# A change to a kernel

A Trainium2 kernel in raw Bass. Each change is traced through the code before it is run; then its result is given, and at the end why.

## The inputs

From the reference program:

~~~python
D_MODEL = 1024
BATCH = 1
SEQ = 512
DEPTH = 4
N_MIXERS = 3
N_NSA = (DEPTH + 2) // 3
N_SGU = (DEPTH + 1) // 3
N_POOL = DEPTH // 3
RMS_EPS = 1e-6
LN_EPS = 1e-5
NEG_INF = -1e30
FORCE_SCORE = 1e9
NSA_HEADS = 16
NSA_KV_GROUPS = 4
NSA_HPG = NSA_HEADS // NSA_KV_GROUPS
NSA_HEAD_DIM = D_MODEL // NSA_HEADS
CMP_BLOCK = 32
CMP_STRIDE = 16
CMP_HIDDEN = 4 * NSA_HEAD_DIM
SEL_BLOCK = 64
SEL_TOPN = 16
WINDOW = 512
NSA_QBLOCK = 64
NSA_IN = NSA_HEADS * NSA_HEAD_DIM + 6 * NSA_KV_GROUPS * NSA_HEAD_DIM + 3 * NSA_HEADS
ROPE_THETA = 500000.0
ROPE_DIM = NSA_HEAD_DIM // 4
SGU_GROUPS = 8
SGU_WIDTH = D_MODEL
SGU_GROUP_DIM = SGU_WIDTH // SGU_GROUPS
SGU_CHUNK = 128
POOL_WINDOWS = (2, 4, 8, 16)
POOL_GROUPS = len(POOL_WINDOWS)
POOL_WIDTH = D_MODEL
POOL_GROUP_DIM = POOL_WIDTH // POOL_GROUPS
FFN_HIDDEN = -(-8 * D_MODEL // (3 * 256)) * 256
kernel_name = 'hybrid_nsa_gmlp_pool_swiglu_trunk'
~~~

The reference program's inputs, by name, type and shape:

~~~text
x: float32 [1, 512, 1024]
positions: int32 [1, 512]
mix_norm: float32 [4, 1024]
ffn_norm: float32 [4, 1024]
final_norm: float32 [1024]
nsa_w_in: float32 [2, 1024, 2608]
nsa_cmp_pos_k: float32 [2, 32, 64]
nsa_cmp_k_w1: float32 [2, 2048, 256]
nsa_cmp_k_w2: float32 [2, 256, 64]
nsa_cmp_pos_v: float32 [2, 32, 64]
nsa_cmp_v_w1: float32 [2, 2048, 256]
nsa_cmp_v_w2: float32 [2, 256, 64]
nsa_w_out: float32 [2, 1024, 1024]
sgu_w_in: float32 [1, 1024, 2048]
sgu_ln_g: float32 [1, 1024]
sgu_ln_b: float32 [1, 1024]
sgu_w_s: float32 [1, 8, 128, 128]
sgu_b_s: float32 [1, 8, 128]
sgu_w_out: float32 [1, 1024, 1024]
pool_w_in: float32 [1, 1024, 1024]
pool_w_grp: float32 [1, 4, 256, 256]
pool_scale: float32 [1, 1024]
pool_w_out: float32 [1, 1024, 1024]
ffn_w_gate_up: float32 [4, 1024, 5632]
ffn_w_down: float32 [4, 2816, 1024]
~~~

## The kernel

This version passes the check below. Parts that the changes do not touch are left out, as marked.

~~~python
from contextlib import ExitStack
import numpy as np
import concourse.bass as bass
from concourse import mybir
F32 = mybir.dt.float32
F32R = mybir.dt.float32r
BF16 = mybir.dt.bfloat16
I32 = mybir.dt.int32
ALU = mybir.AluOpType
ACT = mybir.ActivationFunctionType
AX = mybir.AxisListType
P = 128
S = 512
D = 1024
MT = D // P
TT = S // P
HEADS, GROUPS, DH = 16, 4, 64
NCMP = 32
HIDDEN_TILES = 22
PARTS = (8, 8, 6)
BW = 1024
RING = 4
RAW = 2
AHEAD = RING - 1
KCW = S + 16
POOL_PAD = 16
RMS_EPS, LN_EPS, NEG = 1e-6, 1e-5, -1e30
ROPE_THETA, ROPE_DIM = 500000.0, 16
# ... lines 29 to 31 left out
(KC, VC, KS, KWIN, W1K, W1V, W2, Q, GATE, V, NSA_OUT) = (0, 2, 4, 6, 8, 12, 16, 17, 25, 26, 30)
SGU_V, SGU_WS, SGU_U, SGU_OUT = 0, 8, 9, 17
# ... lines 34 to 38 left out
PAR = {}
# ... lines 40 to 44 left out
PAR_COLS = _at
CON = {"ident": 0, "swap": 128, "causal": 256, "tril": 384, "cmask": 512, "end": 512 + TT * P}
CON_COLS = CON["end"]
class Plan:
    def __init__(self, mixers):
        self.mixers = mixers
        self.mix, self.ffn, self.nsa = [], [], []
        b = a = 0
        for kind, _ in mixers:
# ... lines 54 to 59 left out
        self.blocks = b
# ... lines 61 to 66 left out
        up = self.ffn[l] + sum(2 * n + MT for n in PARTS[:p])
        return up, up + 2 * PARTS[p]
# ... lines 69 to 78 stand in the diff
    out = []
    for i in range(ITEMS):
        n = HEADS_PER_PACK[i % TT]
        out += [(i, 0, 1)] + [(i, r, n) for r in range(1, 9, n)]
# ... lines 83 to 89 stand in the diff
def rank(p):
    return sum(1 for k in range(p + 1) if BY_DVE[k] == BY_DVE[p])
# ... lines 92 to 99 stand in the diff
    with ctx:
        home = {}
# ... lines 102 to 105 left out
        def over(name, shape, base, at):
            return nc.alloc_sbuf_tensor_at(name, shape, F32, offset=home[base] + 4 * at)
        def sem(name):
            return ctx.enter_context(nc.semaphore(name))
        x = sb("x", [P, MT, S], F32)
        xs_hi = sb("xs_hi", [P, MT, S], F32R)
        xs_lo = sb("xs_lo", [P, MT, S], F32R)
        raw = sb("raw", [P, RAW, BW], F32)
        w_hi = sb("w_hi", [P, RING, BW], F32R)
        w_lo = sb("w_lo", [P, RING, BW], F32R)
        hid_hi = sb("hid_hi", [P, MT, S], F32R)
        hid_lo = sb("hid_lo", [P, MT, S], F32R)
        mix_hi = sb("mix_hi", [P, MT, S], F32R)
# ... lines 119 to 124 left out
        work2 = sb("work2", [P, 2, S], F32)
        rope = sb("rope", [P, 2, S], F32)
        sm_hi = sb("sm_hi", [P, GROUPS, 4 * DH], F32R)
        sm_lo = sb("sm_lo", [P, GROUPS, 4 * DH], F32R)
        par = sb("par", [P, PAR_COLS], F32)
        ident = sb("ident", [P, P], F32)
        tril = sb("tril", [P, P], BF16)
        ones = sb("ones", [P, P], F32R)
        swap = sb("swap", [P, P], F32R)
        ident_b = sb("ident_b", [P, P], BF16)
        causal_b = sb("causal_b", [P, P], BF16)
# ... lines 136 to 139 left out
        nmax = sb("nmax", [P, 4, 4], F32)
# ... lines 141 to 148 left out
        bank = [ctx.enter_context(nc.psum_tensor(f"bank{i}", [P, S], F32)) for i in range(4)]
        pair = ctx.enter_context(nc.psum_tensor("bank45", [P, 2, S], F32))
# ... lines 151 to 158 stand in the diff
        vbd = [vstat[:, 0:4 * VW], vstat[:, 4 * VW:8 * VW], vbd2[:, :], vbd3[:, :]]
        key_hi = hid_hi[:, :, :].rearrange("p (r g) t -> p r g t", r=2)
        key_lo = hid_lo[:, :, :].rearrange("p (r g) t -> p r g t", r=2)
# ... lines 162 to 164 left out
        qf = big[:, 0:MT * S].rearrange("p (m t) -> p m t", m=MT)
        sgu_v = big[:, 0:TT * D].rearrange("p (t c) -> p t c", t=TT)
        sq_hi = sm_hi[:, 0:2, :].rearrange("p a b -> p (a b)")
        sq_lo = sm_lo[:, 0:2, :].rearrange("p a b -> p (a b)")
# ... lines 169 to 180 stand in the diff
            return ap.bitcast(F32)
        def tile(t, m):
# ... lines 183 to 187 left out
        raw_full = [sem(f"raw_full{i}") for i in range(RAW)]
        par_full, con_full, pos_full, x_full, bs_full = (sem(n) for n in (
            "par_full", "con_full", "pos_full", "x_full", "bs_full"))
        out_done = sem("out_done")
        w_hi_ready, w_lo_ready = sem("w_hi_ready"), sem("w_lo_ready")
        block_done = sem("block_done")
        taken = sem("taken")
        xs_hi_ready, xs_lo_ready = sem("xs_hi_ready"), sem("xs_lo_ready")
        sq_step = sem("sq_step")
        sq_hi_ready, sq_lo_ready = sem("sq_hi_ready"), sem("sq_lo_ready")
        norm_sum, var_ready, std_ready, norm_step = (sem(n) for n in (
            "norm_sum", "var_ready", "std_ready", "norm_step"))
# ... lines 200 to 204 left out
        rq_hi_ready, rq_lo_ready, swapped, rot_b, rotated = (sem(n) for n in (
# ... lines 206 to 208 left out
        cm_full, cm_hi_ready, cm_lo_ready = sem("cm_full"), sem("cm_hi_ready"), sem("cm_lo_ready")
        ch_full, ch_hi_ready = sem("ch_full"), sem("ch_hi_ready")
        kcmp_hi, vcmp_full = sem("kcmp_hi"), sem("vcmp_full")
        vbd_zero, vbd_ready, val_ones = sem("vbd_zero"), sem("vbd_ready"), sem("val_ones")
        gate_turned, gate_ready, gate_masked = sem("gate_turned"), sem("gate_ready"), sem("gate_masked")
        q_hi_ready, q_lo_ready = sem("q_hi_ready"), sem("q_lo_ready")
        score_ready, max_ready, cmax_ready, prob_ready = (sem(n) for n in (
            "score_ready", "max_ready", "cmax_ready", "prob_ready"))
        prob_t, pt_act, pt_dve, pv_done = sem("prob_t"), sem("pt_act"), sem("pt_dve"), sem("pv_done")
# ... lines 218 to 225 stand in the diff
        pool_step, d_full, d_hi, d_lo, y_hi, y_lo, z_pad = (sem(n) for n in (
            "pool_step", "d_full", "d_hi", "d_lo", "y_hi", "y_lo", "z_pad"))
        y_out = sem("y_out")
        def wait_copied(eng, a, p):
            if p >= 0:
                eng.wait_ge(pt_dve if BY_DVE[p] else pt_act,
                            a * (DVE_PACKS if BY_DVE[p] else ACT_PACKS) + rank(p))
        norm_of_mixer = lambda l: 2 * l
        norm_of_ffn = lambda l: 2 * l + 1
        def wait_past(eng, sem_, value):
            if not (type(value) is int and value <= 0):
                eng.wait_ge(sem_, value)
# ... lines 238 to 299 left out
            def attention(l, a):
                for i in range(ITEMS):
                    e = ITEMS * a + i
                    gp.wait_ge(cs_scaled, e + 1)
                    wait_past(gp, osum_t, e)
                    nc.gpsimd.tensor_tensor(osum, branch[:, 0, :], branch[:, 1, :], ALU.add).then_inc(cs_added, 1)
                    gp.wait_ge(w_scaled, e + 1)
                    gp.wait_ge(cs_added, e + 1)
                    nc.gpsimd.tensor_tensor(osum, osum, branch[:, 2, :], ALU.add).then_inc(osum_ready, 1)
# ... lines 309 to 318 left out
        def _(act):
# ... lines 320 to 327 left out
            def split_after(b, slot):
                split(b + AHEAD, (slot + AHEAD) % RING)
# ... lines 330 to 332 left out
            def sum_split(n):
                act.wait_ge(sq_step, (2 * MT - 1) * (n + 1))
                nc.scalar.activation(sq_hi, work[:, 0, :], ACT.Copy).then_inc(sq_hi_ready, 1)
            def root(n):
                act.wait_ge(var_ready, 2 * (n + 1))
                nc.scalar.activation(rstat[:, :], vstat[:, :], ACT.Sqrt).then_inc(std_ready, 1)
            def out_projection(l):
                n, b0 = norm_of_ffn(l), plan.out_block(l)
                s0 = b0 % RING
                with act.Fori(0, MT // RING) as i:
                    for k in range(RING):
                        split_after(i * RING + (b0 + k), (s0 + k) % RING)
                        xs_high(n, i * RING + k)
# ... lines 346 to 384 left out
            def nsa(l, a):
# ... lines 386 to 451 left out
                for j in range(4):
                    if j == 3:
# ... lines 454 to 532 stand in the diff
                    nc.scalar.activation(mix_hi[:, m, :], tmp[:, 3, :], ACT.Copy).then_inc(mix_hi_ready, 1)
                out_projection(l)
# ... lines 535 to 584 left out
        def _(dve):
# ... lines 586 to 590 left out
            def split_after(b, slot):
                split(b + AHEAD, (slot + AHEAD) % RING)
# ... lines 593 to 597 left out
            def sum_split(n):
                dve.wait_ge(sq_hi_ready, n + 1)
                nc.vector.tensor_tensor(sq_lo, work[:, 0, :], f32(sq_hi), ALU.subtract).then_inc(sq_lo_ready, 1)
# ... lines 601 to 611 left out
            def norm(n):
                dve.wait_ge(norm_sum, n + 1)
                nc.vector.tensor_scalar(vstat[:, 0:S], bank[4][:, :], 1.0 / D, RMS_EPS, ALU.mult, ALU.add
                                        ).then_inc(var_ready, 1)
                nc.vector.tensor_scalar(vstat[:, S:S + 2 * TT], bank[5][:, 0:2 * TT], 1.0 / D, RMS_EPS, ALU.mult,
                                        ALU.add).then_inc(var_ready, 1)
                dve.wait_ge(std_ready, n + 1)
                both = work[:, :, :].rearrange("p a b -> p (a b)")[:, 0:S + 2 * TT]
                rsqrt_steps(vstat[:, :], rstat[:, :], both, norm_step, 5 * n)
# ... lines 621 to 623 left out
            def out_projection(l):
                n, b0 = norm_of_ffn(l), plan.out_block(l)
                s0 = b0 % RING
                with dve.Fori(0, MT // RING) as i:
                    for k in range(RING):
                        b, slot, m = i * RING + (b0 + k), (s0 + k) % RING, i * RING + k
                        split_after(b, slot)
                        add_residual(m, b, slot)
                        dve.wait_ge(taken, b + 1)
                        xs_low(n, m, m + MT * n)
# ... lines 634 to 679 left out
            def nsa(l, a):
# ... lines 681 to 780 left out
                split_after(b, slot)
                dve.wait_ge(block_done, b + 1)
# ... lines 783 to 794 stand in the diff
                                        ).then_inc(gate_masked, 1)
# ... lines 796 to 839 stand in the diff
                    dve.wait_ge(den_step, 4 * (i0 + i) + 2)
                    wait_past(dve, cs_added, i0 + i)
                    nc.vector.tensor_tensor(
                        branch[:, 0:2, :].rearrange("p c (j v) -> p c j v", v=DH), o[:, :, :, 0:DH],
                        d.unsqueeze(3).broadcast_to([P, 2, 4, DH]), ALU.mult).then_inc(cs_scaled, 1)
                def normalize_w(i):
# ... lines 846 to 852 stand in the diff
                    dve.wait_ge(den_step, 4 * (i0 + i) + 4)
                    wait_past(dve, osum_ready, i0 + i)
                    nc.vector.tensor_tensor(
                        branch[:, 2, :].rearrange("p (j v) -> p j v", v=DH), o[:, :, 0:DH],
                        d.unsqueeze(2).broadcast_to([P, 4, DH]), ALU.mult).then_inc(w_scaled, 1)
                def out_low(i):
                    g, t = i // TT, i % TT
                    tiles = (slice(None), slice(2 * g, 2 * g + 2), bass.ts(t, P))
# ... lines 861 to 895 stand in the diff
                split_after(B + SGU_WS, (B + SGU_WS) % RING)
                dve.wait_ge(taken, B + 8)
                for t in range(TT):
                    nc.vector.bn_aggr(mv[:, t, :], bnst[:, t, :, :].rearrange("p a b -> p (a b)")).then_inc(ln_step, 1)
                dve.wait_ge(ln_step, TT)
                nc.vector.tensor_scalar(lstd[:, 0, :], mv[:, :, 1], LN_EPS, None, ALU.add).then_inc(ln_var, 1)
                dve.wait_ge(ln_std, 1)
                rsqrt_steps(lstd[:, 0, :], lstd[:, 1, :], lstd[:, 2, :], ln_step, TT)
# ... lines 904 to 915 stand in the diff
                        out=bias_t[:, bass.ts(g, P)], in0=bank[4 + g // 4][:, bass.ts(g % 4, P)],
                        scalar=col("ln_b", g), in1=bs_t[:, bass.ts(g, P)], op0=ALU.mult, op1=ALU.add
# ... lines 918 to 925 stand in the diff
                    dve.wait_ge(taken, B + SGU_U)
                    nc.vector.scalar_tensor_tensor(
# ... lines 928 to 930 left out
                        op0=ALU.mult, op1=ALU.add).then_inc(sv_ready, 1)
                    dve.wait_ge(sv_ready, m + 1)
# ... lines 933 to 1035 left out
        def _(pe):
            def mm(out_, w, v, start, stop):
                return nc.tensor.matmul(out_, w, v, start=start, stop=stop)
            def mm3(out_, w, v, start, stop):
                mm(out_, w[0], v[0], start, False)
                mm(out_, w[0], v[1], False, False)
                return mm(out_, w[1], v[0], False, stop)
            def wslot(slot, at, n=P):
                return w_hi[:, slot, at:at + n], w_lo[:, slot, at:at + n]
            def open_block(b):
# ... lines 1046 to 1054 stand in the diff
                last.then_inc(block_done, 1)
            xs = lambda k: (xs_hi[:, k, :], xs_lo[:, k, :])
            hid = lambda k: (hid_hi[:, k, :], hid_lo[:, k, :])
            mix = lambda k: (mix_hi[:, k, :], mix_lo[:, k, :])
            def norm(n):
                pe.wait_ge(sq_lo_ready, n + 1)
                if n == 0:
                    pe.wait_ge(ones_ready, 1)
                mm(bank[4][:, :], ones[:, :], sq_hi, True, False)
                mm(bank[4][:, :], ones[:, :], sq_lo, False, True)
                for t in range(TT):
# ... lines 1066 to 1077 stand in the diff
                    up, down = plan.part_block(l, p)
                    s0 = up % RING
                    t0 = HIDDEN_TILES * l + 8 * p
                    first = 0
                    if p == 0:
# ... lines 1083 to 1086 left out
                        first = 1
# ... lines 1088 to 1095 left out
            def swap_rows(rho):
                pe.wait_ge(rq_lo_ready, rho + 1)
                if not (type(rho) is int and rho == 0):
# ... lines 1099 to 1114 stand in the diff
                B = plan.mix[l]
# ... lines 1116 to 1142 left out
                for q in range(2):
                    last = mm3(bank[6][:, 0:DH], (ch_hi[:, 2 + q, :], ch_lo[:, 2 + q, :]),
                               wslot(slot, 2 * P + q * DH, DH), q == 0, q == 1)
                last.then_inc(block_done, 1)
                with pe.Fori(0, 2) as i:
                    for k in range(RING):
                        project(i * RING + (B + Q + k), (B + Q + k) % RING, MT, xs)
                        if k:
                            swap_rows(i * RING + (14 * a + 6 + k - 1))
# ... lines 1152 to 1221 stand in the diff
                    pe.wait_ge(osum_ready, i0 + i + 1)
                    wait_past(pe, o_lo_ready, i0 + i)
# ... lines 1224 to 1266 stand in the diff
                n = norm_of_mixer(l)
# ... lines 1268 to 1302 left out
def _tiles(w, nk=MT):
# ... lines 1304 to 1339 left out
        both = np.stack([gate, lin], axis=1)
# ... lines 1341 to 1350 left out
    def put(name, v, at=0):
# ... lines 1352 to 1365 left out
    half = ROPE_DIM // 2
# ... lines 1367 to 1378 left out
    half = ROPE_DIM // 2
# ... lines 1380 to 1394 left out
    plan = Plan(mixers)
# ... lines 1396 to 1411 left out
~~~

## The check

Each version is built for the chip and then run in the instruction-level simulator with its race detector on. The run must end, and the outputs must be finite and agree with the reference within bounds. A version can fail by a data race, a semaphore race, a deadlock, NaN or inf, wrong values, a read of memory that it has not written, or a refusal by the build. The simulator fills memory that was never written with NaN and refuses most reads of bytes that still belong to an earlier tile. The race detector takes semaphore waits and drains, with what follows from them, as order. Queue order serves between TensorE's matmuls and transposes, except in the row-tile case below; on another engine it does not order a compute instruction's write after an earlier compute instruction's read, whatever the distance. It also counts as data races, when nothing orders them, two engines on one PSUM bank and 32-partition quadrant, reads included; two matmuls from different row tiles of one tiling mode into one bank and quadrant; and two Pool instructions in which different Q7 cores both read or both write the same 16 partitions, the cores being counted from each operand's start partition. A wait on an engine's compute instruction covers its earlier compute instructions. Most reads of SBUF or PSUM bytes last written under another tensor's name are refused, padding included.

## Change 1, to the kernel above

~~~diff
--- before.py
+++ after.py
@@ -69,10 +69,6 @@
     def norm_blocks(self, n):
         return self.out_block(n // 2) if n % 2 else self.part_block(n // 2 - 1, 2)[1]
 ITEMS = GROUPS * TT
-UNITS = 9 * ITEMS
-TURN, MULT = 3, 5
-POST_CS, POST_W, SUM_T, OUT_T = 10, 14, 17, 18
-LAST = 9 * (ITEMS - 1) + OUT_T + 1
 HEADS_PER_PACK = (4, 2, 1, 1)
 VW = DH + 1
 def packs_of_layer():
@@ -83,7 +79,13 @@
     return out
 PACKS = packs_of_layer()
 NPACKS = len(PACKS)
-PACK_OF = {9 * i + r + q: (p, q, q == n - 1) for p, (i, r, n) in enumerate(PACKS) for q in range(n)}
+FIRST = [next(p for p, k in enumerate(PACKS) if k[0] == i) for i in range(ITEMS)]
+LAST_S = [max(p for p, k in enumerate(PACKS) if k[0] == i and k[1] <= 4) for i in range(ITEMS)]
+LAST_W = [max(p for p, k in enumerate(PACKS) if k[0] == i) for i in range(ITEMS)]
+TURN, MULT = 2, 3
+SCALE, SUM_T, OUT_T = MULT + 1, MULT + 3, MULT + 4
+Q_HI = 5
+STEPS = NPACKS + OUT_T
 BY_DVE = [r >= 5 for _, r, _ in PACKS]
 DVE_PACKS = sum(BY_DVE)
 ACT_PACKS = NPACKS - DVE_PACKS
@@ -92,8 +94,8 @@
 def pack_width(p):
     i, r, n = PACKS[p]
     return P if r == 0 else n * P * (i % TT + 1)
-def packs_through(i, r):
-    return PACK_OF[9 * i + r][0] + 1
+def items_at(s, marks, lag):
+    return [i for i in range(ITEMS) if marks[i] + lag == s]
 def build(nc, x_in, positions, stream, params, consts, b_s, out, mixers=MIXERS):
     plan = Plan(mixers)
     ctx = ExitStack()
@@ -151,8 +153,8 @@
         bank += [pair[:, 0, :], pair[:, 1, :]]
         bank += [ctx.enter_context(nc.psum_tensor(f"bank{i}", [P, S], F32)) for i in (6, 7)]
         tmp = tmp_all[:, 0:4 * S].rearrange("p (k t) -> p k t", k=4)
-        q_st = xs_hi[:, 0:4, :]
-        q_by_half = q_st.rearrange("p (jj h) t -> p h jj t", h=2)
+        q_home = [mix_hi[:, 4:8, :], mix_hi[:, 4:8, :], xs_hi[:, 0:4, :], xs_hi[:, 0:4, :]]
+        q_by_half = [q.rearrange("p (jj h) t -> p h jj t", h=2) for q in q_home]
         val = tmp_all[:, :].rearrange("p (t b c) -> p t b c", t=TT, c=VW)
         prob, pt = attn[:, 0:4, :], attn[:, 4:8, :]
         osum = branch[:, 3, :]
@@ -169,12 +171,9 @@
         ch_hi = sm_hi[:, 2:4, :].rearrange("p a (b n) -> p (a b) n", b=2)
         ch_lo = sm_lo[:, 2:4, :].rearrange("p a (b n) -> p (a b) n", b=2)
         vc_f = tmp[:, 3, 0:VW]
-        ws_hi = sm_hi[:, :, :].rearrange("p a b -> p (a b)")
-        ws_lo = sm_lo[:, :, :].rearrange("p a b -> p (a b)")
+        ws = over("ws", [P, 8 * P], "hid_hi", 0)
         bias_t = work[:, :, :].rearrange("p a b -> p (a b)")
         bs_t = work2[:, :, :].rearrange("p a b -> p (a b)")
-        v_hi = hid_hi[:, :, :].rearrange("p m t -> p (m t)").rearrange("p (t c) -> p t c", t=TT)
-        v_lo = hid_lo[:, :, :].rearrange("p m t -> p (m t)").rearrange("p (t c) -> p t c", t=TT)
         con = big[:, 0:CON_COLS]
         rrow, rcol = rstat[:, 0:S], rstat[:, S:S + 2 * TT].rearrange("p (t c) -> p t c", c=2)
         def f32(ap):
@@ -218,8 +217,8 @@
         den_step, cs_scaled, w_scaled, cs_added, osum_ready = (sem(n) for n in (
             "den_step", "cs_scaled", "w_scaled", "cs_added", "osum_ready"))
         osum_t, o_hi_ready, o_lo_ready = sem("osum_t"), sem("o_hi_ready"), sem("o_lo_ready")
-        v_gelu, ln_step, ln_var, ln_std, vn_ready, vn_hi, vn_lo = (sem(n) for n in (
-            "v_gelu", "ln_step", "ln_var", "ln_std", "vn_ready", "vn_hi", "vn_lo"))
+        v_gelu, ln_step, ln_var, ln_std, vn_ready, row_sums = (sem(n) for n in (
+            "v_gelu", "ln_step", "ln_var", "ln_std", "vn_ready", "row_sums"))
         ws_masked, bias_ready, u_gelu, mixed, sv_ready, mix_full, mix_hi_ready, mix_lo_ready = (
             sem(n) for n in ("ws_masked", "bias_ready", "u_gelu", "mixed", "sv_ready", "mix_full",
                              "mix_hi_ready", "mix_lo_ready"))
@@ -454,79 +453,79 @@
                         act.wait_ge(gate_turned, a + 1)
                         for t in range(TT):
                             nc.scalar.activation(gates[:, t, :, :].rearrange("p a b -> p (a b)"),
-                                                 bank[6][:, P * t:P * t + 3 * HEADS], ACT.Sigmoid,
+                                                 bank[(B + V) % RING][:, P * t:P * t + 3 * HEADS], ACT.Sigmoid,
                                                  scale=rcol[:, t, 0:1]).then_inc(gate_ready, 1)
                     split_after(B + V + j, (B + V + j) % RING)
-                act.wait_ge(block_done, B + V + 4)
+                    if j >= 2:
+                        queries_high(a, 2 * (j - 2))
+                        queries_high(a, 2 * (j - 2) + 1)
                 attention(l, a)
                 out_projection(l)
+            def queries_high(a, i):
+                g, t = i // TT, i % TT
+                for h in range(2):
+                    nc.scalar.activation(q_by_half[g][64 * h:64 * h + 64, h, :, bass.ts(t, P)],
+                                         qf[64 * h:64 * h + 64, 2 * g:2 * g + 2, bass.ts(t, P)],
+                                         ACT.Copy, scale=DH ** -0.5).then_inc(q_hi_ready, 1)
             def attention(l, a):
-                u0, i0 = UNITS * a, ITEMS * a
-                def queries_high(i):
-                    g, t = i // TT, i % TT
-                    for h in range(2):
-                        nc.scalar.activation(q_by_half[64 * h:64 * h + 64, h, :, bass.ts(t, P)],
-                                             qf[64 * h:64 * h + 64, 2 * g:2 * g + 2, bass.ts(t, P)],
-                                             ACT.Copy, scale=DH ** -0.5).then_inc(q_hi_ready, 1)
-                def copy_pack(x):
-                    p, _, whole = PACK_OF[x]
-                    if whole and not BY_DVE[p]:
-                        act.wait_ge(prob_t, u0 + x + 1)
-                        wait_past(act, pv_done, NPACKS * a + p - 3)
+                p0, i0 = NPACKS * a, ITEMS * a
+                def copy_pack(p):
+                    if not BY_DVE[p]:
                         w = pack_width(p)
+                        act.wait_ge(prob_t, p0 + p + 1)
+                        wait_past(act, pv_done, p0 + p - 3)
                         nc.scalar.activation(pt[:, p % 4, 0:w], bank[2 + p % 2][:, 0:w], ACT.Copy
                                              ).then_inc(pt_act, 1)
-                def exponents(s):
-                    act.wait_ge(max_ready, u0 + s + 1)
-                    if s % 9 == 0:
-                        nc.scalar.activation(prob[:, s % 4, 0:P], prob[:, s % 4, 0:P], ACT.Exp).then_inc(prob_ready, 1)
+                def exponents(p):
+                    i, r, n = PACKS[p]
+                    act.wait_ge(max_ready, p0 + p + 1)
+                    if r == 0:
+                        nc.scalar.activation(prob[:, p % 4, 0:P], prob[:, p % 4, 0:P], ACT.Exp).then_inc(prob_ready, 1)
                     else:
-                        w = P * (s // 9 % TT + 1)
-                        wait_past(act, prob_t, u0 + s - 3)
-                        nc.scalar.activation(prob[:, s % 4, 0:w], bank[s % 2][:, 0:w], ACT.Exp,
-                                             bias=nmax[:, s % 4, 0:1]).then_inc(prob_ready, 1)
+                        w = P * (i % TT + 1)
+                        wait_past(act, prob_t, p0 + p - 3)
+                        for j in range(n):
+                            last = nc.scalar.activation(prob[:, p % 4, bass.ts(j, w)], bank[p % 2][:, bass.ts(j, w)],
+                                                        ACT.Exp, bias=nmax[:, p % 4, j:j + 1])
+                        last.then_inc(prob_ready, 1)
                 def out_high(i):
                     g, t = i // TT, i % TT
                     act.wait_ge(osum_t, i0 + i + 1)
                     nc.scalar.activation(mix_hi[:, 2 * g:2 * g + 2, bass.ts(t, P)],
                                          bank[7][:, 0:2 * P].rearrange("p (m q) -> p m q", m=2), ACT.Copy
                                          ).then_inc(o_hi_ready, 1)
-                queries_high(0)
-                for s in range(LAST):
-                    if 0 <= s - TURN < UNITS:
+                for s in range(STEPS):
+                    if 0 <= s - TURN < NPACKS:
                         copy_pack(s - TURN)
-                    if s < UNITS:
+                    if s < NPACKS:
                         exponents(s)
-                        if s % 9 == 5 and s // 9 + 1 < ITEMS:
-                            queries_high(s // 9 + 1)
-                    if s >= OUT_T and (s - OUT_T) % 9 == 0:
-                        out_high((s - OUT_T) // 9)
+                    for i in items_at(s, FIRST, -Q_HI):
+                        if i >= TT:
+                            queries_high(a, i)
+                    for i in items_at(s, LAST_W, OUT_T):
+                        out_high(i)
             def sgu(l):
-                B = plan.mix[l]
-                sum_split(norm_of_mixer(l))
+                B, n = plan.mix[l], norm_of_mixer(l)
+                sum_split(n)
                 for half in range(2):
                     for j in range(4):
                         b = B + 4 * half + j
+                        if half == 0 and j == 2:
+                            root(n)
+                            act.dma_start(bs_t, b_s.partition_broadcast(P)).then_inc(bs_full, 16)
                         split_after(b, b % RING)
-                        if half == 0 and j == 0:
-                            root(norm_of_mixer(l))
-                            act.dma_start(bs_t, b_s.partition_broadcast(P)).then_inc(bs_full, 16)
-                            act.wait_ge(norm_step, 5 * (norm_of_mixer(l) + 1))
+                    if half == 0:
+                        act.wait_ge(norm_step, 5 * (n + 1))
                     act.wait_ge(block_done, B + 4 * half + 4)
                     for t in range(TT):
-                        nc.scalar.activation(sgu_v[:, t, bass.ts(half, S)], bank[(B + t) % RING][:, :],
+                        src = bank[4 + t] if half else bank[(B + t) % RING]
+                        nc.scalar.activation(sgu_v[:, t, bass.ts(half, S)], src[:, :],
                                              ACT.Gelu_apprx_tanh, scale=rcol[:, t, 0:1]).then_inc(v_gelu, 1)
                 split_after(B + SGU_WS, (B + SGU_WS) % RING)
                 act.wait_ge(ln_var, 1)
                 nc.scalar.activation(lstd[:, 1, :], lstd[:, 0, :], ACT.Sqrt).then_inc(ln_std, 1)
-                for t in range(TT):
-                    act.wait_ge(vn_ready, t + 1)
-                    nc.scalar.activation(v_hi[:, t, :], sgu_v[:, t, :], ACT.Copy).then_inc(vn_hi, 1)
-                    if t < 3:
-                        split_after(B + SGU_U + t, (B + SGU_U + t) % RING)
                 for m in range(MT):
-                    if m + 3 < MT:
-                        split_after(B + SGU_U + m + 3, (B + SGU_U + m + 3) % RING)
+                    split_after(B + SGU_U + m, (B + SGU_U + m) % RING)
                     act.wait_ge(taken, B + SGU_U + m + 1)
                     nc.scalar.activation(tmp[:, 1, :], tmp[:, 0, :], ACT.Gelu_apprx_tanh).then_inc(u_gelu, 1)
                     act.wait_ge(mix_full, m + 1)
@@ -783,12 +782,15 @@
                 nc.vector.tensor_copy(work2[:, 0, :], bank[slot][:, :]).then_inc(taken, 1)
                 for j in range(4):
                     split_after(B + V + j, (B + V + j) % RING)
+                    if j >= 2:
+                        queries_low(a, 2 * (j - 2))
+                        queries_low(a, 2 * (j - 2) + 1)
                 dve.wait_ge(vbd_ready, 16 * (a + 1))
                 nc.vector.memset(val[:, :, :, DH:VW], 1.0).then_inc(val_ones, 1)
                 dve.wait_ge(block_done, B + V + 4)
                 for t in range(TT):
                     nc.vector.tensor_scalar(val[:, t, :, 0:DH],
-                                            bank[(B + V + t) % RING][:, :].rearrange("p (b c) -> p b c", c=DH),
+                                            bank[4 + t][:, :].rearrange("p (b c) -> p b c", c=DH),
                                             rcol[:, t, 0:1], None, ALU.mult).then_inc(taken, 1)
                 dve.wait_ge(gate_ready, 4 * (a + 1))
                 nc.vector.tensor_scalar(gates[:, 0, 0, :], gates[:, 0, 0, :], col("anyvalid", 0), None, ALU.mult
@@ -796,44 +798,45 @@
                 dve.wait_ge(gate_masked, a + 1)
                 attention(l, a)
                 out_projection(l)
+            def queries_low(a, i):
+                g, t = i // TT, i % TT
+                for h in range(2):
+                    dve.wait_ge(q_hi_ready, 2 * (ITEMS * a + i) + h + 1)
+                    nc.vector.scalar_tensor_tensor(
+                        out=q_by_half[g][64 - 64 * h:128 - 64 * h, h, :, bass.ts(t, P)],
+                        in0=qf[64 * h:64 * h + 64, 2 * g:2 * g + 2, bass.ts(t, P)], scalar=DH ** -0.5,
+                        in1=f32(q_by_half[g][64 * h:64 * h + 64, h, :, bass.ts(t, P)]), op0=ALU.mult,
+                        op1=ALU.subtract).then_inc(q_lo_ready, 1)
             def attention(l, a):
-                u0, i0 = UNITS * a, ITEMS * a
-                def queries_low(i):
-                    g, t = i // TT, i % TT
-                    for h in range(2):
-                        dve.wait_ge(q_hi_ready, 2 * (i0 + i) + h + 1)
-                        nc.vector.scalar_tensor_tensor(
-                            out=q_by_half[64 - 64 * h:128 - 64 * h, h, :, bass.ts(t, P)],
-                            in0=qf[64 * h:64 * h + 64, 2 * g:2 * g + 2, bass.ts(t, P)], scalar=DH ** -0.5,
-                            in1=f32(q_by_half[64 * h:64 * h + 64, h, :, bass.ts(t, P)]), op0=ALU.mult,
-                            op1=ALU.subtract).then_inc(q_lo_ready, 1)
-                def maximum(s):
-                    dve.wait_ge(score_ready, u0 + s + 1)
-                    if s % 9 == 0:
-                        sc = bank[s % 2][:, 0:P].rearrange("p (j n) -> p j n", j=4)
-                        nc.vector.tensor_reduce(nmax[:, s % 4, :], sc, AX.X, ALU.max, negate=True
+                p0, i0 = NPACKS * a, ITEMS * a
+                def maximum(p):
+                    i, r, n = PACKS[p]
+                    dve.wait_ge(score_ready, p0 + p + 1)
+                    if r == 0:
+                        sc = bank[p % 2][:, 0:P].rearrange("p (j n) -> p j n", j=4)
+                        nc.vector.tensor_reduce(nmax[:, p % 4, :], sc, AX.X, ALU.max, negate=True
                                                 ).then_inc(cmax_ready, 1)
-                        dve.wait_ge(cmax_ready, i0 + s // 9 + 1)
-                        wait_past(dve, prob_t, u0 + s - 3)
+                        dve.wait_ge(cmax_ready, i0 + i + 1)
+                        wait_past(dve, prob_t, p0 + p - 3)
                         nc.vector.tensor_tensor(
-                            prob[:, s % 4, 0:P].rearrange("p (j n) -> p j n", j=4), sc,
-                            nmax[:, s % 4, :].unsqueeze(2).broadcast_to([P, 4, NCMP]), ALU.add
+                            prob[:, p % 4, 0:P].rearrange("p (j n) -> p j n", j=4), sc,
+                            nmax[:, p % 4, :].unsqueeze(2).broadcast_to([P, 4, NCMP]), ALU.add
                         ).then_inc(max_ready, 1)
                     else:
-                        nc.vector.tensor_reduce(nmax[:, s % 4, 0:1], bank[s % 2][:, 0:P * (s // 9 % TT + 1)], AX.X,
+                        sc = bank[p % 2][:, 0:pack_width(p)]
+                        nc.vector.tensor_reduce(nmax[:, p % 4, 0:n], sc.rearrange("p (j w) -> p j w", j=n), AX.X,
                                                 ALU.max, negate=True).then_inc(max_ready, 1)
-                def copy_pack(x):
-                    p, _, whole = PACK_OF[x]
-                    if whole and BY_DVE[p]:
-                        dve.wait_ge(prob_t, u0 + x + 1)
-                        wait_past(dve, pv_done, NPACKS * a + p - 3)
+                def copy_pack(p):
+                    if BY_DVE[p]:
                         w = pack_width(p)
+                        dve.wait_ge(prob_t, p0 + p + 1)
+                        wait_past(dve, pv_done, p0 + p - 3)
                         nc.vector.tensor_copy(pt[:, p % 4, 0:w], bank[2 + p % 2][:, 0:w]).then_inc(pt_dve, 1)
                 def normalize_cs(i):
                     g, t = i // TT, i % TT
                     d = rden[:, 0:2, :]
                     o = pair[:, :, 0:4 * VW].rearrange("p c (j v) -> p c j v", v=VW)
-                    dve.wait_ge(pv_done, NPACKS * a + packs_through(i, 4))
+                    dve.wait_ge(pv_done, p0 + LAST_S[i] + 1)
                     nc.vector.reciprocal(d, o[:, :, :, DH]).then_inc(den_step, 1)
                     dve.wait_ge(den_step, 4 * (i0 + i) + 1)
                     nc.vector.tensor_tensor(d, d, gates[:, t, 0:2, 4 * g:4 * g + 4], ALU.mult).then_inc(den_step, 1)
@@ -846,7 +849,7 @@
                     g, t = i // TT, i % TT
                     d = rden[:, 2, :]
                     o = bank[6][:, 0:4 * VW].rearrange("p (j v) -> p j v", v=VW)
-                    dve.wait_ge(pv_done, NPACKS * a + packs_through(i, 8))
+                    dve.wait_ge(pv_done, p0 + LAST_W[i] + 1)
                     nc.vector.reciprocal(d, o[:, :, DH]).then_inc(den_step, 1)
                     dve.wait_ge(den_step, 4 * (i0 + i) + 3)
                     nc.vector.tensor_tensor(d, d, gates[:, t, 2, 4 * g:4 * g + 4], ALU.mult).then_inc(den_step, 1)
@@ -861,35 +864,39 @@
                     dve.wait_ge(o_hi_ready, i0 + i + 1)
                     nc.vector.tensor_tensor(mix_lo[tiles], bank[7][:, 0:2 * P].rearrange("p (m q) -> p m q", m=2),
                                             f32(mix_hi[tiles]), ALU.subtract).then_inc(o_lo_ready, 1)
-                queries_low(0)
-                for s in range(LAST):
-                    if s < UNITS:
+                for s in range(STEPS):
+                    if s < NPACKS:
                         maximum(s)
-                    if 0 <= s - TURN < UNITS:
+                    if 0 <= s - TURN < NPACKS:
                         copy_pack(s - TURN)
-                    if s < UNITS and s % 9 == 5 and s // 9 + 1 < ITEMS:
-                        queries_low(s // 9 + 1)
-                    for at, work_of in ((POST_CS, normalize_cs), (POST_W, normalize_w), (OUT_T, out_low)):
-                        if s >= at and (s - at) % 9 == 0 and (s - at) // 9 < ITEMS:
-                            work_of((s - at) // 9)
+                    for i in items_at(s, FIRST, 1 - Q_HI):
+                        if i >= TT:
+                            queries_low(a, i)
+                    for i in items_at(s, LAST_S, SCALE):
+                        normalize_cs(i)
+                    for i in items_at(s, LAST_W, SCALE):
+                        normalize_w(i)
+                    for i in items_at(s, LAST_W, OUT_T):
+                        out_low(i)
             def sgu(l):
-                B = plan.mix[l]
-                sum_split(norm_of_mixer(l))
+                B, n = plan.mix[l], norm_of_mixer(l)
+                def mask_weights():
+                    b = B + SGU_WS
+                    low = tril[:, :].unsqueeze(1).broadcast_to([P, 8, P])
+                    dve.wait_ge(w_hi_ready, b + 1)
+                    nc.vector.tensor_tensor(ws[:, :].rearrange("p (g t) -> p g t", g=8),
+                                            raw[:, b % RAW, :].rearrange("p (g t) -> p g t", g=8), low, ALU.mult
+                                            ).then_inc(w_lo_ready, 1)
+                sum_split(n)
                 for half in range(2):
                     for j in range(4):
                         b = B + 4 * half + j
-                        split_after(b, b % RING)
-                        if half == 0 and j == 0:
-                            norm(norm_of_mixer(l))
-                    if half:
-                        slot = (B + SGU_WS) % RING
-                        low = tril[:, :].unsqueeze(1).broadcast_to([P, 8, P])
-                        dve.wait_ge(w_lo_ready, B + SGU_WS + 1)
-                        for dst, src in ((ws_hi, w_hi), (ws_lo, w_lo)):
-                            nc.vector.tensor_tensor(
-                                dst.rearrange("p (g t) -> p g t", g=8),
-                                f32(src[:, slot, :]).rearrange("p (g t) -> p g t", g=8), low, ALU.mult
-                            ).then_inc(ws_masked, 1)
+                        if half == 0 and j == 2:
+                            norm(n)
+                        if b + AHEAD == B + SGU_WS:
+                            mask_weights()
+                        else:
+                            split_after(b, b % RING)
                     for t in range(TT):
                         dve.wait_ge(v_gelu, 4 * half + t + 1)
                         nc.vector.bn_stats(bnst[:, t, half, :], sgu_v[:, t, bass.ts(half, S)]).then_inc(taken, 1)
@@ -904,12 +911,7 @@
                 for t in range(TT):
                     nc.vector.tensor_scalar(sgu_v[:, t, :], sgu_v[:, t, :], mv[:, t, 0:1], lstd[:, 1, t:t + 1],
                                             ALU.subtract, ALU.mult).then_inc(vn_ready, 1)
-                    dve.wait_ge(vn_hi, t + 1)
-                    nc.vector.tensor_tensor(v_lo[:, t, :], sgu_v[:, t, :], f32(v_hi[:, t, :]), ALU.subtract
-                                            ).then_inc(vn_lo, 1)
-                    if t < 3:
-                        split_after(B + SGU_U + t, (B + SGU_U + t) % RING)
-                dve.wait_ge(block_done, B + SGU_WS + 1)
+                dve.wait_ge(row_sums, 1)
                 dve.wait_ge(bs_full, 16)
                 for g in range(8):
                     nc.vector.scalar_tensor_tensor(
@@ -918,8 +920,7 @@
                     ).then_inc(bias_ready if g < 7 else taken, 1)
                 for m in range(MT):
                     b = B + SGU_U + m
-                    if m + 3 < MT:
-                        split_after(b + 3, (b + 3) % RING)
+                    split_after(b, b % RING)
                     dve.wait_ge(block_done, b + 1)
                     nc.vector.tensor_tensor(tmp[:, 0, :], bank[b % RING][:, :], rrow, ALU.mult).then_inc(taken, 1)
                     dve.wait_ge(mixed, m + 1)
@@ -1046,9 +1047,14 @@
                 pe.wait_ge(w_lo_ready, b + 1)
                 if not (type(b) is int and b < RING):
                     pe.wait_ge(taken, b - RING + 1)
-            def project(b, slot, nk, mov, ready=None):
-                open_block(b)
+            def project(b, slot, nk, mov, ready=None, opened=False, before=None):
+                if opened:
+                    pe.wait_ge(w_lo_ready, b + 1)
+                else:
+                    open_block(b)
                 for k in range(nk):
+                    if before is not None:
+                        before(k)
                     if ready is not None:
                         pe.wait_ge(ready[0], ready[1] + k + 1)
                     last = mm3(bank[slot][:, :], wslot(slot, k * P), mov(k), k == 0, k == nk - 1)
@@ -1066,12 +1072,15 @@
                     mm(bank[5][:, 2 * t:2 * t + 2], sq_hi[:, bass.ts(t, P)], ones[:, 0:2], True, False)
                     last = mm(bank[5][:, 2 * t:2 * t + 2], sq_lo[:, bass.ts(t, P)], ones[:, 0:2], False, True)
                 last.then_inc(norm_sum, 1)
-            def out_projection(l, ready=None):
+            def out_projection(l, ready=None, before=None):
                 b0 = plan.out_block(l)
                 s0 = b0 % RING
-                with pe.Fori(0, MT // RING) as i:
+                for k in range(RING):
+                    project(b0 + k, (s0 + k) % RING, MT, mix, ready if k == 0 else None,
+                            before=before if k == 0 else None)
+                with pe.Fori(1, MT // RING) as i:
                     for k in range(RING):
-                        project(i * RING + (b0 + k), (s0 + k) % RING, MT, mix, ready if k == 0 else None)
+                        project(i * RING + (b0 + k), (s0 + k) % RING, MT, mix)
             def ffn(l):
                 n = norm_of_ffn(l)
                 for p, tiles in enumerate(PARTS):
@@ -1099,16 +1108,17 @@
                     pe.wait_ge(rot_b, rho)
                 mm(bank[5][:, :], swap[:, :], sq_hi, True, False)
                 mm(bank[5][:, :], swap[:, :], sq_lo, False, True).then_inc(swapped, 1)
-            def values(b0, banks, free, amid=None):
-                pe.wait_ge(taken, free)
+            def values(b0, banks, amid=None, ready=None, spare=0):
                 for j in range(4):
                     pe.wait_ge(w_lo_ready, b0 + j + 1)
                     for kk in range(2):
                         k = 2 * j + kk
+                        if ready is not None:
+                            pe.wait_ge(xs_lo_ready, ready + k + 1)
                         for t in range(TT):
                             x_t = (xs_hi[:, k, bass.ts(t, P)], xs_lo[:, k, bass.ts(t, P)])
                             last = mm3(bank[banks[t]][:, :], x_t, wslot((b0 + j) % RING, kk * S, S), k == 0, k == 7)
-                    last.then_inc(block_done, 1)
+                    last.then_inc(block_done, 1 + spare * (j == 3))
                     if j == 1 and amid is not None:
                         amid()
             def nsa(l, a):
@@ -1152,70 +1162,65 @@
                     swap_rows(i * RING + (14 * a + 6 + RING - 1))
                 project(B + GATE, (B + GATE) % RING, MT, xs)
                 def turn_gates():
+                    pe.wait_ge(taken, B + V)
                     for t in range(TT):
-                        last = nc.tensor.transpose(bank[6][:, bass.ts(t, P)], work2[:, 0, bass.ts(t, P)], ident[:, :])
+                        last = nc.tensor.transpose(bank[(B + V) % RING][:, bass.ts(t, P)],
+                                                   work2[:, 0, bass.ts(t, P)], ident[:, :])
                     last.then_inc(gate_turned, 1)
-                values(B + V, [(B + V + t) % RING for t in range(TT)], B + V, turn_gates)
-                attention(l, a)
-                pe.wait_ge(o_lo_ready, ITEMS * (a + 1))
-                out_projection(l)
+                pe.wait_ge(rot_b, 14 * (a + 1))
+                values(B + V, range(4, 8), turn_gates)
+                out_projection(l, before=attention(l, a))
             def attention(l, a):
-                u0, i0 = UNITS * a, ITEMS * a
-                pe.wait_ge(taken, plan.mix[l] + NSA_OUT)
+                p0, i0 = NPACKS * a, ITEMS * a
+                pe.wait_ge(gate_ready, TT * (a + 1))
                 pe.wait_ge(key_hi_ready, 16 * (a + 1))
                 pe.wait_ge(key_lo_ready, 16 * (a + 1))
-                pe.wait_ge(val_ones, a + 1)
                 pe.wait_ge(vbd_ready, 16 * (a + 1))
-                def scores(s):
-                    i, r = s // 9, s % 9
+                def scores(p):
+                    i, first, n = PACKS[p]
                     g, t = i // TT, i % TT
-                    dst = bank[s % 2]
-                    wait_past(pe, prob_ready, u0 + s - 1)
-                    if r == 0:
+                    dst = bank[p % 2]
+                    wait_past(pe, prob_ready, p0 + p - 1)
+                    if first == 0:
                         pe.wait_ge(q_lo_ready, 2 * (i0 + i + 1))
                         mm(dst[:, 0:P], ident_b[:, :], cmask_b[:, t, :], True, False)
                         for j in range(4):
-                            q = q_st[:, j, bass.ts(t, P)]
+                            q = q_home[g][:, j, bass.ts(t, P)]
                             mm(dst[:, bass.ts(j, NCMP)], q, kc_hi[:, bass.ts(g, NCMP)], False, False)
                             last = mm(dst[:, bass.ts(j, NCMP)], q, kc_lo[:, bass.ts(g, NCMP)], False, j == 3)
                     else:
-                        br, j = (r - 1) // 4, (r - 1) % 4
-                        q = q_st[:, j, bass.ts(t, P)]
                         w = P * (t + 1)
-                        mm(dst[:, 0:w], q, key_hi[:, br, g, 0:w], True, False)
-                        mm(dst[:, 0:w], q, key_lo[:, br, g, 0:w], False, False)
-                        last = mm(dst[:, bass.ts(t, P)], ident_b[:, :], causal_b[:, :], False, True)
+                        for k in range(n):
+                            br, j = (first + k - 1) // 4, (first + k - 1) % 4
+                            q = q_home[g][:, j, bass.ts(t, P)]
+                            mm(dst[:, bass.ts(k, w)], q, key_hi[:, br, g, 0:w], True, False)
+                            mm(dst[:, bass.ts(k, w)], q, key_lo[:, br, g, 0:w], False, False)
+                            last = mm(dst[:, bass.ts(k * (t + 1) + t, P)], ident_b[:, :], causal_b[:, :], False, True)
                     last.then_inc(score_ready, 1)
-                def turn(x):
-                    p, place, _ = PACK_OF[x]
-                    blocks = 1 if x % 9 == 0 else x // 9 % TT + 1
-                    pe.wait_ge(prob_ready, u0 + x + 1)
-                    if place == 0:
-                        wait_copied(pe, a, p - 2)
-                    for kb in range(blocks):
-                        last = nc.tensor.transpose(bank[2 + p % 2][:, bass.ts(place * blocks + kb, P)],
-                                                   prob[:, x % 4, bass.ts(kb, P)], ident[:, :])
+                def turn(p):
+                    pe.wait_ge(prob_ready, p0 + p + 1)
+                    wait_copied(pe, a, p - 2)
+                    for k in range(pack_width(p) // P):
+                        last = nc.tensor.transpose(bank[2 + p % 2][:, bass.ts(k, P)], prob[:, p % 4, bass.ts(k, P)],
+                                                   ident[:, :])
                     last.then_inc(prob_t, 1)
-                def products(x):
-                    p, _, whole = PACK_OF[x]
-                    if not whole:
-                        return
+                def products(p):
                     i, first, n = PACKS[p]
                     g, t = i // TT, i % TT
                     wait_copied(pe, a, p)
                     if first == 0:
+                        if i == 0:
+                            pe.wait_ge(taken, plan.mix[l] + NSA_OUT)
+                            pe.wait_ge(val_ones, a + 1)
                         wait_past(pe, cs_scaled, i0 + i)
                         last = mm(bank[4][:, 0:4 * VW], pt[:, p % 4, 0:P], vbd[g], True, True)
                     else:
-                        if first == 1:
-                            wait_past(pe, cs_scaled, i0 + i)
                         if first == 5:
                             wait_past(pe, w_scaled, i0 + i)
-                        for r in range(first, first + n):
-                            br, j = (r - 1) // 4, (r - 1) % 4
+                        for k in range(n):
+                            br, j = (first + k - 1) // 4, (first + k - 1) % 4
                             for kb in range(t + 1):
-                                last = mm(bank[5 + br][:, bass.ts(j, VW)],
-                                          pt[:, p % 4, bass.ts((r - first) * (t + 1) + kb, P)],
+                                last = mm(bank[5 + br][:, bass.ts(j, VW)], pt[:, p % 4, bass.ts(k * (t + 1) + kb, P)],
                                           val[:, kb, g + GROUPS * br, :], kb == 0, kb == t)
                     last.then_inc(pv_done, 1)
                 def turn_out(i):
@@ -1224,43 +1229,58 @@
                     for m in range(2):
                         last = nc.tensor.transpose(bank[7][:, bass.ts(m, P)], osum[:, bass.ts(m, P)], ident[:, :])
                     last.then_inc(osum_t, 1)
-                for s in range(LAST):
-                    if s < UNITS:
+                for s in range(NPACKS + SUM_T):
+                    if s < NPACKS:
                         scores(s)
-                    if 0 <= s - TURN < UNITS:
+                    if 0 <= s - TURN < NPACKS:
                         turn(s - TURN)
-                    if 0 <= s - MULT < UNITS:
+                    if 0 <= s - MULT < NPACKS:
                         products(s - MULT)
-                    if s >= SUM_T and (s - SUM_T) % 9 == 0 and (s - SUM_T) // 9 < ITEMS:
-                        turn_out((s - SUM_T) // 9)
+                    for i in items_at(s, LAST_W, SUM_T):
+                        if i < ITEMS - 1:
+                            turn_out(i)
+                def last_out(k):
+                    if k == 0:
+                        pe.wait_ge(o_lo_ready, i0 + ITEMS - TT)
+                    if k == 6:
+                        turn_out(ITEMS - 1)
+                        pe.wait_ge(o_lo_ready, i0 + ITEMS)
+                return last_out
             def sgu(l):
-                B = plan.mix[l]
-                n = norm_of_mixer(l)
-                for k in range(MT):
-                    pe.wait_ge(xs_lo_ready, MT * n + k + 1)
-                norm(n)
-                for half in range(2):
-                    values(B + 4 * half, [(B + t) % RING for t in range(TT)], B + 4 * half)
-                b = B + SGU_WS
-                pe.wait_ge(ws_masked, 2)
+                B, n = plan.mix[l], norm_of_mixer(l)
+                pe.wait_ge(taken, B)
+                values(B, [(B + t) % RING for t in range(TT)], lambda: norm(n), MT * n)
+                pe.wait_ge(var_ready, 2 * (n + 1))
+                values(B + 4, range(4, 8), spare=1)
+                def unit(m):
+                    b = B + SGU_U + m
+                    if m < RING:
+                        pe.wait_ge(v_gelu, 4)
+                        project(b, b % RING, MT, xs, opened=True)
+                    else:
+                        project(b, b % RING, MT, xs)
+                def mixing(q):
+                    if q == 0:
+                        pe.wait_ge(vn_ready, TT)
+                        pe.wait_ge(v_gelu, 8)
+                    if q >= 2:
+                        pe.wait_ge(sv_ready, q - 1)
+                    for t in range(TT):
+                        last = mm(bank[6 + q % 2][:, bass.ts(t, P)], sgu_v[:, t, bass.ts(q, P)],
+                                  ws[:, bass.ts(q, P)], True, True)
+                    last.then_inc(mixed, 1)
+                unit(0)
+                pe.wait_ge(w_lo_ready, B + SGU_WS + 1)
+                pe.wait_ge(v_gelu, 6)
                 for h in range(2):
-                    mm(bank[4 + h][:, :], ones[:, :], ws_hi[:, bass.ts(h, S)], True, False)
-                    last = mm(bank[4 + h][:, :], ones[:, :], ws_lo[:, bass.ts(h, S)], False, True)
-                last.then_inc(block_done, 1)
-                for m in range(MT + 3):
-                    if m >= 3:
-                        q = m - 3
-                        if q == 0:
-                            pe.wait_ge(vn_lo, TT)
-                        if q >= 2:
-                            pe.wait_ge(sv_ready, q - 1)
-                        for t in range(TT):
-                            last = mm3(bank[6 + q % 2][:, bass.ts(t, P)],
-                                       (v_hi[:, t, bass.ts(q, P)], v_lo[:, t, bass.ts(q, P)]),
-                                       (ws_hi[:, bass.ts(q, P)], ws_lo[:, bass.ts(q, P)]), True, True)
-                        last.then_inc(mixed, 1)
-                    if m < MT:
-                        project(B + SGU_U + m, (B + SGU_U + m) % RING, MT, xs)
+                    last = mm(bank[4 + h][:, :], f32(ones[:, :]), ws[:, bass.ts(h, S)], True, True)
+                last.then_inc(row_sums, 1)
+                done = 0
+                for m, upto in ((1, 0), (2, 1), (3, 3), (4, 5), (5, 6), (6, 7), (7, 8)):
+                    unit(m)
+                    for q in range(done, upto):
+                        mixing(q)
+                    done = upto
                 out_projection(l, (mix_lo_ready, 0))
             def pool(l):
                 B = plan.mix[l]
~~~

### Trace

1. Hunks in order.
- Constants: UNITS and PACK_OF go; FIRST, LAST_S, LAST_W, TURN=2, MULT=3, SCALE=4, SUM_T=6, OUT_T=7, Q_HI=5, STEPS=111 arrive.
- `q_home`: `mix_hi[:, 4:8]` for groups 0 and 1, `xs_hi[:, 0:4]` for 2 and 3.
- `ws` becomes F32 laid over `hid_hi`; `v_hi`, `v_lo`, `vn_hi`, `vn_lo` go; `row_sums` arrives.
- ACT: gates read bank `(B + V) % RING`; four early query items; loops step by pack; SGU drops the v split.
- DVE: mirrors this; V values come from banks 4..7; `mask_weights` reads `raw`.
- PE: `project` gains `opened` and `before`; `values` gains `ready` and `spare`; attention goes by pack; the last output turn moves into the out projection; SGU uses fp32 matmuls.

2. Pack marks. A group has items of 3, 5, 9 and 9 packs, 26 in all, so NPACKS=104. FIRST = 0, 3, 8, 17, 26, ...; LAST_W[15]=103. Every pack stays in one branch (r=1..4 or 5..8), so LAST_S and LAST_W are the last packs of banks 5 and 6. Widths are 4·128, 2·256, 384 and 512, within one bank.

3. Can the scores corrupt one another? With t=0, four groups sit in one bank, each with `start=True`. A later start clears bits of the whole bank. The PSUM page of the Trainium skill says bits are cleared and not data, and each earlier group is already finished, so the values stand.

4. Slots of the pack pipeline. `scores(p)` waits prob_ready p-1, so packs through p-2 are exponentiated before bank p%2 is reused; that also frees nmax[p%4]. `exponents(p)` (for the r=0 packs `maximum(p)` on DVE) waits prob_t p-3, so pack p-4 has been turned. `turn(p)` waits for the copy of p-2. `copy_pack(p)` waits pv_done p-3, so pack p-4 is multiplied. Each reuse is covered.

5. Does that pipeline stall? At PE step s, scores(s) needs exponents(s-2), turn(s-2) the same, products(s-3) the copy made at step s-1, on ACT before exponents(s-1), on DVE after maximum(s-1). At t=0, products of the next item's r=0 pack is at FIRST+6 and needs cs_scaled from DVE step FIRST+5; its pv_done came at PE step FIRST+4. `first == 5` of the next item is later than normalize_w at FIRST+6. No cycle. den_step order cs, w, cs, w holds because LAST_S[i+1] exceeds LAST_W[i].

6. The removed `if first == 1` wait on cs_scaled: the r=0 pack of the same item waits it, and comes first on PE; bank 5 is covered.

7. Queries. Items 0 and 1 at j=2, 2 and 3 at j=3, then item 4 at ACT step 21, item 5 at 24, item 15 last: q_hi_ready counts in order. Item 4 overwrites item 0's columns in `mix_hi`; packs 0..2 were scored well before step 21, where ACT has waited max_ready. Group 2 writes `xs_hi` at step 47, after PE finished V. `out_high(8)` overwrites `mix_hi[:, 4:6]` after osum_t, behind all group 1 scores (last pack 51).

8. Are qf tiles 0 and 1 final when ACT reads them at j=2? The old wait was block_done B+V+4. The new path is the hidden `split` wait, after PE waited `rot_b` 14(a+1), the eighth query tile. Items 0..3 need only tiles 0 and 1, six rotations earlier. The lines that finish a rotation are left out; nothing printed contradicts the order.

9. Gates and V. `turn_gates` waits taken B+V, which is 26 blocks including GATE, before reading work2 and writing bank `(B + V) % RING`; that bank's old block B+22 is taken. Scores wait gate_ready 4(a+1), so ACT's reads are over. V goes to banks 4..7; bank 5 is freed by rot_b. The r=0 product of item 0 waits taken B+30, so val is read out before bank 4 is rewritten. DVE's `queries_low` at j=2 waits only ACT's j=2 queries, which need nothing later from DVE.

10. Last output. PE's loop ends at s=109 and skips turn_out(15). In the first out block, k=0 waits o_lo_ready 12, which covers mix tiles 0..5; k=6 turns item 15 and waits 16. Banks 0..3 are free since products(103) waited its copy. DVE's out_low(15) at step 110 needs o_hi_ready, for which ACT's out_high(15) needs osum_t, which PE gives at k=6. Bank 7 is distinct from the open accumulation. Static blocks 0..3 plus `Fori(1, 2)` make eight.

11. SGU front. PE values j=0,1 need w_lo B+1 and B+2; norm follows block_done of j=1. DVE splits B+3, B+4 before norm, and ACT likewise before root: no cycle. `var_ready` 2(n+1) frees banks 4 and 5 for half 1.

12. mask_weights: b=B+5 gives b+3=B+8. It waits w_hi_ready B+9, hence the raw load is ordered, writes `ws` and increments w_lo_ready in place of the split. hid_hi's earlier PE reads precede norm_sum, which DVE waited. PE reads `ws` after w_lo_ready B+9, under the same name. Later blocks are split as B+9, B+10, B+11, then B+12+m.

13. spare: block_done jumps from B+7 to B+9 at j=3, so a wait for B+9 means w slot of B+8 is free; nothing on PE reads that slot. An increment of 2 is unusual: the Trainium skill's overview says compute semaphores step by 1, but the Bass notes say only that they can. No printed check refuses it.

14. Units. m<4 waits v_gelu 4, covering ACT's reads of banks 0..3; m=4 waits taken B+10, that of unit 0. Row sums wait v_gelu 6 for banks 4 and 5; mixing(0) waits v_gelu 8 for banks 6 and 7. mixing(2) after unit 3 needs sv_ready 1; DVE m=0 needs unit 0 and mixed 1, both earlier. Unit 4's split is at DVE m=1, which needs mixed 2 at its end only. mixing(4) needs sv_ready 3, hence mixed 3. mixing(7) needs sv_ready 6; DVE m=5 splits B+17 with unit 4 done. No stall.

15. Operands: sgu_v, ws and f32(ones) are all fp32 in SBUF, N=512 or 128, one bank. Full fp32 replaces the three-term split, so precision holds.

16. The riskiest accesses are the early qf read and the +2 increment. The first rests on rot_b plus the split's block_done wait, the second on block_done counting as a threshold. No certain fault emerged; a pass is forecast.

Verdict before the run: it passes the check (chance of passing: 77 in 100).

### Result

The version passed the check.

## Why change 1 passed

A near version failed with a data race:

~~~text
PsumBankConflict: PSUM bank conflict (core 0): PE WRITE(bank45) and the earlier DVE READ(bank45) both use PSUM bank 5, partitions 0-31, and nothing orders them: the earlier instruction is DVE instruction #148 and engine PE is only synchronized with DVE instructions through #147.
Prior Instruction I-4862 : DVE TensorTensor wait:S[swapped]>=R[DVE_tmp_4838] out=[dt.float32@work2_set+512:[[1024, 128], [1, 512]]] in=[dt.float32@bank45_set+512:[[1024, 128], [1, 512]], dt.float32@work_set+512:[[1024, 128], [1, 512]]] op=AluOpType.mult  update:S[rot_b]++1
[cut]
~~~

From that version to this one:

~~~diff
--- before.py
+++ after.py
@@ -1168,5 +1168,5 @@
                                                    work2[:, 0, bass.ts(t, P)], ident[:, :])
                     last.then_inc(gate_turned, 1)
-                pe.wait_ge(taken, B + GATE)
+                pe.wait_ge(rot_b, 14 * (a + 1))
                 values(B + V, range(4, 8), turn_gates)
                 out_projection(l, before=attention(l, a))
~~~

The riskiest place is the move of V from `bank[(B + V + t) % RING]` to `values(B + V, range(4, 8), turn_gates)`. Bank 5 is also where `swap_rows` leaves its product, and DVE reads it there with an update of `rot_b`. Each NSA layer runs 14 rotations; the last, `rho` = 14a+13, waits only for `rot_b` 14a+13, which leaves its own read open. `pe.wait_ge(rot_b, 14 * (a + 1))` waits for that read.

The near version had `pe.wait_ge(taken, B + GATE)`, that is B+25, which reaches the last query block B+24 and not the multiply. Its message names PE's write and DVE #148, `update:S[rot_b]++1`, on bank 5, with PE synchronized only through #147. That #148 is the last rotation is likely; the message does not give `rho`. The `taken, B + V` wait in `turn_gates` comes after j=1, when bank 5 is already written.

In the kernel before the change V stayed in the ring banks, and bank 5 was next written only behind `taken, plan.mix[l] + NSA_OUT`.

The rule comes from the checker and the message: two engines on one bank and quadrant need an order. The PSUM page says the chip raises `PSUM_COLLISION` on an overlap; no chip run is shown.

The trace in hindsight. The forecast was right. Step 9 decided it: "bank 5 is freed by rot_b". Recounted, the query swaps are 14a+6 to 14a+13, so the count 14(a+1) covers all of them. Step 8 rests on the left-out `split` and rotation lines, as it says; step 12 also leans on the unprinted ACT split for the raw load. Step 16 ranked the early qf read and the +2 increment highest, while the near run failed at the bank 5 reuse, which step 9 had closed without dwelling on the last rotation. The pass settles, for the simulator alone, the qf order and the `spare` increment.

To carry over. When matmul output moves to a PSUM bank that another engine has been reading, check that the wait reaches the last reader's own increment or a later compute instruction's that covers it, not just a count raised before that read.
